# A change to a kernel

A Trainium2 kernel in Tile. Each change is traced through the code before it is run; then its result is given, and at the end why.

## The inputs

From the reference program:

~~~python
D_MODEL = 2048
BATCH = 1
SEQ = 1024
DEPTH = 1
GRID_W = 64
PLE_DIM = 256
D_ATTN = 1024
N_HEADS = 8
N_KV_HEADS = 2
HEAD_DIM = D_ATTN // N_HEADS
ROPE_THETA = 10000.0
Q_BLOCK = 128
D_SSM = 1024
SSM_GROUP = 16
N_SSM_GROUPS = D_SSM // SSM_GROUP
SSM_STATE = 64
DT_MIN = 0.001
DT_MAX = 0.1
D_MIX = D_ATTN + D_SSM
D_KV = N_KV_HEADS * HEAD_DIM
IN_SPLITS = (D_ATTN, D_KV, D_KV, D_ATTN, D_SSM, D_SSM)
D_IN = sum(IN_SPLITS)
EPS = 1e-6
kernel_name = "hybrid_gqa_axialrope_bis5_block"
~~~

The reference program's inputs, by name, type and shape:

~~~text
x: float32 [1, 1024, 2048]
p: float32 [1, 1, 1024, 256]
norm_mix: float32 [1, 2048]
w_in: float32 [1, 2048, 4608]
q_norm: float32 [1, 128]
k_norm: float32 [1, 128]
ssm_a_re: float32 [1, 2, 64, 64]
ssm_a_im: float32 [1, 2, 64, 64]
ssm_log_dt: float32 [1, 2, 64]
ssm_b_re: float32 [1, 2, 64, 64, 16]
ssm_b_im: float32 [1, 2, 64, 64, 16]
ssm_c_re: float32 [1, 2, 64, 16, 64]
ssm_c_im: float32 [1, 2, 64, 16, 64]
ssm_d: float32 [1, 1024]
w_glu: float32 [1, 1024, 2048]
b_glu: float32 [1, 2048]
w_out: float32 [1, 2048, 2048]
norm_ple: float32 [1, 2048]
w_ple_gate: float32 [1, 2048, 2048]
w_ple_proj: float32 [1, 256, 2048]
norm_final: float32 [2048]
~~~

## The kernel

This version passes the check below. Parts that the changes do not touch are left out, as marked.

~~~python
import math
from contextlib import ExitStack
import concourse.bass as bass
import concourse.tile as tile
from concourse import mybir
from concourse.masks import make_identity
from concourse._compat import with_exitstack
F32 = mybir.dt.float32
F32R = mybir.dt.float32r
I32 = mybir.dt.int32
ALU = mybir.AluOpType
AF = mybir.ActivationFunctionType
AX = mybir.AxisListType
SEQ = 1024
DM = 2048
KD = 16
# ... lines 17 to 20 left out
NG = 64
# ... lines 22 to 33 left out
class Lazy:
    def __init__(self, make):
        self.make, self.t = make, None
    def get(self):
        if self.t is None:
# ... lines 39 to 42 left out
def ssm_params(nc, pool, are, aim, ldt, sgn, prm_a, prm_b):
# ... lines 44 to 50 left out
    def tt(a, b, op, out=None, eng=nc.vector):
        out = new() if out is None else out
# ... lines 53 to 56 left out
    def ts(a, s1, op0, s2=None, op1=None, out=None):
        out = new() if out is None else out
        if s2 is None:
# ... lines 60 to 63 left out
    def stt(a, s, b, op0, op1, out=None):
        out = new() if out is None else out
# ... lines 66 to 69 left out
    def horner(x, coefs):
        acc = ts(x, coefs[-1], ALU.mult)
        for c in coefs[-2::-1]:
            acc = stt(acc, c, x, ALU.add, ALU.mult)
        return acc
# ... lines 75 to 98 left out
    def copy(out, a, eng=nc.vector):
        ops.append(lambda: eng.tensor_copy(g(out), g(a)))
    def power(re, im, k, rot):
        pl = nc.gpsimd
        n = 1 << k
        if k == 0:
            ops.append(lambda: pl.memset(prm_a[:, :, re], 1.0))
            ops.append(lambda: pl.memset(prm_a[:, :, im], 0.0))
            for c, r in ((re, 0), (im, 1)):
                copy(prm_a[:, :, c + 1], rot[:, r], pl)
            return
        sh = (128, NG, n)
        src = [prm_a[:, :, c : c + n] for c in (re, im)]
# ... lines 112 to 114 left out
        for o, x, op in ((0, 0, ALU.subtract), (1, 1, ALU.add)):
            tt(src[0], by[x], ALU.mult, t[0], pl)
            tt(src[1], by[1 - x], ALU.mult, t[1], pl)
# ... lines 118 to 132 left out
    half = ts(k, 0.5, ALU.mult)
    d = tt(half, rnd(half), ALU.subtract)
# ... lines 135 to 144 left out
    for _ in range(3):
        ph = cmul(ph, ph)
    rot = pair()
    copy(rot[:, 0], ph[:, 0])
    ts(ph[:, 1], sgn, ALU.mult, out=rot[:, 1])
    conj = pair()
    copy(conj[:, 0], ph[:, 0])
# ... lines 152 to 180 left out
    for n in range(T + 1):
        if n < T:
            for part, t in ((fw, T - 1 - n), (bw, n)):
                copy(cols(part, P_W + t, 8), e[part])
        if n > 0:
            c = cmul(e, conj)
            for part, t in ((fw, T - n), (bw, n - 1)):
                copy(cols(part, P_E + 8 + t, 8), c[part])
# ... lines 189 to 195 left out
class Kernel:
    NBIG = 33
    BUFS = {
        "W": 2, "tab": 1, "E": 1, "WT": 1, "r1": 1, "r2": 1, "vr": 1, "z": 1,
        "tz": 2, "tq": 2, "zz": 1, "t4": 1,
    }
    XRAW = ("tz", "tq", "zz", "t4")
# ... lines 203 to 205 left out
    def __init__(self, ctx, tc, ins, out):
        self.tc, self.nc, self.ctx = tc, tc.nc, ctx
        self.i, self.out = ins, out
        def pool(name, **kw):
            return ctx.enter_context(tc.tile_pool(name=name, **kw))
# ... lines 211 to 214 left out
        self.ps = pool("ps", bufs=1, space=bass.MemoryType.PSUM)
        self.dr = pool("dr", bufs=1, space=bass.MemoryType.DRAM)
        self.ncyc = 0
        self.bgs, self.fq, self.nt, self.paced = [], [], 0, False
    def bg(self, gen):
        self.bgs.append(gen)
    def tick(self):
# ... lines 222 to 227 left out
        if self.fq and self.fq[0][0] <= self.nt and (not self.paced or self.nt % 5 != 4):
# ... lines 229 to 232 left out
    def b4(self, name, shape=(128, SEQ), dt=F32):
        return self.big.tile(list(shape), dt, name=name, tag="big")
    def t2k(self, tag, shape=(128, 512), dt=F32):
        pool = self.sm if tag in self.XRAW else self.sp
        return pool.tile(list(shape), dt, name=tag, tag=tag, bufs=self.BUFS[tag])
    def cyc(self, tags=CYCLE):
        self.ncyc += 1
        return self.t2k(tags[(self.ncyc - 1) % len(tags)])
    def psA(self, name):
        return self.ps.tile([128, SEQ], F32, name=name, tag="A", bufs=2)
    def psC(self, name, shape=(128, 512)):
        return self.ps.tile(list(shape), F32, name=name, tag="C", bufs=4)
    @staticmethod
    def half(h):
        return slice(512 * h, 512 * h + 512)
    def split(self, H, L, src, scale=None):
        nc = self.nc
        if scale is None:
            nc.scalar.copy(H, src)
            nc.vector.tensor_tensor(L, src, H.bitcast(F32), ALU.subtract)
        else:
            nc.scalar.activation(H, src, AF.Copy, scale=scale)
            nc.vector.scalar_tensor_tensor(L, src, scale, H.bitcast(F32), ALU.mult, ALU.subtract)
    def split_pool(self, H, L, src):
        nc = self.nc
        nc.gpsimd.tensor_copy(H, src)
        nc.gpsimd.tensor_tensor(L, src, H.bitcast(F32), ALU.subtract)
    def rsqrt(self, ss, n, out, ev=None):
        nc = self.nc
        m = ss.shape[-1]
        w = self.t2k("tq", (128, 3, NH * T))
        v, r, t = w[:, 0, :m], w[:, 1, :m], w[:, 2, :m]
        if ev is None:
# ... lines 266 to 271 left out
        nc.vector.tensor_tensor(t, r, r, ALU.mult)
        nc.vector.tensor_tensor(t, t, v, ALU.mult)
        nc.vector.tensor_scalar(t, t, -0.5, 1.5, ALU.mult, ALU.add)
        nc.vector.tensor_tensor(out, r, t, ALU.mult)
    def colsum(self, sqs):
        pc = self.psC("cs")
        for i, sq in enumerate(sqs):
            for b in range(4):
                c, s = 4 * i + b, slice(128 * b, 128 * b + 128)
                self.nc.tensor.matmul(pc[:, c : c + 1], sq[:, s], self.ones[:, 0:1], start=True, stop=True)
        return pc[:, 0 : 4 * len(sqs)]
    def spread(self, cols):
        dg = self.t2k("tq", (128, 4, 128))
        for b in range(4):
            self.nc.vector.tensor_scalar(dg[:, b], self.ident, cols[:, b : b + 1], None, ALU.mult)
        return dg.rearrange("p b c -> p (b c)")
    def rows(self, dg):
        pc = self.psC("bc")
        self.nc.tensor.matmul(pc, self.ones, dg, start=True, stop=True)
        return pc
    def w_plan(self):
        q = []
        def tile_(w, nk):
            q.extend((w[:, 128 * j : 128 * min(j + 4, nk)], min(4, nk - j)) for j in range(0, nk, 4))
        w_in = self.i["w_in"]
        first = self.order[:2]
        for j in range(4):
            for kind, n in first:
                q.append((w_in[self.COL[kind] + n, :, self.half(j)], 4))
        for kind, n in self.order[2:]:
            tile_(w_in[self.COL[kind] + n], KD)
# ... lines 303 to 309 stand in the diff
        self.wi = 0
    def w_dma(self):
        src, k = self.wq[len(self.w_raw)]
        raw = self.wp.tile([128, 512], F32, name="wraw", tag="wraw", bufs=3)
        self.nc.sync.dma_start(raw[:, : k * 128], src)
        self.w_raw.append(raw)
    def w_split(self):
        n = len(self.w_hl)
        k = self.wq[n][1]
        H = self.wp.tile([128, 4, 128], F32R, name="wH", tag="wH", bufs=4)
        L = self.wp.tile([128, 4, 128], F32R, name="wL", tag="wL", bufs=4)
        self.split(H[:, :k], L[:, :k], self.w_raw[n].rearrange("p (k m) -> p k m", m=128)[:, :k])
        self.w_raw[n] = None
        self.w_hl.append((H, L))
    def w_next(self):
        n = self.wi
        while len(self.w_raw) < min(n + self.W_DMA + 1, self.w_end):
            while len(self.w_hl) < len(self.w_raw) - 2:
                self.w_split()
            self.w_dma()
        while len(self.w_hl) < min(n + self.W_SPLIT + 1, self.w_end):
            self.w_split()
        self.wi += 1
        r = self.w_hl[n]
        self.w_hl[n] = None
        return r
    def sw_plan(self):
        self.su = []
        for w, pairs, k0 in (
# ... lines 339 to 344 stand in the diff
        self.sr, self.shl, self.sg = {}, {}, 0
    def sw_dma(self, u, blocks):
        if u < len(self.su):
            for j in blocks:
                r = self.bk.tile([128, 512], F32, name="sraw", tag="sraw", bufs=6)
                self.nc.sync.dma_start(r, self.su[u][j])
                self.sr[u, j] = r
    def sw_sum(self, u, o, a, b, op):
        if o not in self.sr and isinstance(o[1], str):
            self.sr[o] = self.wp.tile([128, 512], F32, name="wraw", tag="wraw", bufs=3)
        eng = self.nc.vector if 18 <= u < 23 else self.nc.gpsimd
        eng.tensor_tensor(self.sr[o], self.sr[a], self.sr[b], op)
    def sw_prep(self, g):
        u, i = divmod(g, 7)
        if u >= len(self.su):
            return
        A11, A12, A21, A22, S1, S2 = ((u, j) for j in (0, 1, 2, 3, "s1", "s2"))
        src = (A11, A12, S2, A11, S1, A12, A22)[i]
        H = self.wp.tile([128, 4, 128], F32R, name="wH", tag="wH", bufs=4)
        L = self.wp.tile([128, 4, 128], F32R, name="wL", tag="wL", bufs=4)
        raw = self.sr[src].rearrange("p (k m) -> p k m", m=128)
        hp = self.ps.tile([128, 4, 128], F32, name="hp", tag="A", bufs=2)
        self.nc.scalar.copy(H, raw)
        self.nc.scalar.copy(hp, H.bitcast(F32))
        self.nc.vector.tensor_tensor(L, raw, hp, ALU.subtract)
        self.shl[g] = (H, L)
        if i == 0:
            self.sw_sum(u, S1, A21, A22, ALU.add)
            self.sw_sum(u, S2, S1, A11, ALU.subtract)
        elif i == 1:
            self.sw_sum(u, A11, A11, A21, ALU.subtract)
            del self.sr[A21]
        elif i == 2:
            self.sw_sum(u, A12, A12, S2, ALU.subtract)
            del self.sr[S2]
        elif i == 3:
            del self.sr[A11]
            self.sw_dma(u + 1, (0, 1))
        elif i == 4:
            del self.sr[S1]
        elif i == 5:
# ... lines 386 to 396 left out
    def consts(self):
# ... lines 398 to 401 left out
        self.g_ple = self.vec[:, 16:32]
        self.g_fin = self.vec[:, 32:48]
        self.b_glu = self.vec[:, 48:64]
        self.g_q = self.vec[:, 64:65]
        self.g_k = self.vec[:, 65:66]
        self.ident = c.tile([128, 128], F32, name="ident")
        make_identity(nc, self.ident)
        self.ones = c.tile([128, 128], F32, name="ones")
        nc.gpsimd.memset(self.ones, 1.0)
        self.dT = c.tile([64, NG], F32, name="dT")
        self.rope_t = c.tile([128, 2, 64], F32, name="rope_t")
        self.Bm = []
        for j in range(2):
            t = c.tile([128, 2, 2, 48], F32, name=f"Bm{j}")
            nc.gpsimd.memset(t, 0.0)
            self.Bm.append(t)
        self.rq = c.tile([128, NH * T], F32, name="rq")
        self.rqs = c.tile([128, NH * T], F32, name="rqs")
        self.rk = c.tile([128, T], F32, name="rk")
        self.ev = c.tile([128, T], F32, name="ev")
        self.xsq = c.tile([128, SEQ], F32, name="xsq")
    def scratch(self):
        def d(name, shape=(128, SEQ)):
            return self.dr.tile(list(shape), F32, name=name)
        self.d_u = [d(f"d_u{n}", (T, 128, C)) for n in range(8)]
        self.d_y = [d(f"d_y{n}", (T, 128, C)) for n in range(8)]
        self.d_ga = [d(f"d_ga{n}") for n in range(8)]
        self.d_gs = [d(f"d_gs{n}") for n in range(8)]
        self.d_q = [d(f"d_q{n}") for n in range(NH)]
        self.d_k = [d(f"d_k{n}") for n in range(NKV)]
        self.d_v = [d(f"d_v{n}") for n in range(NKV)]
        self.d_o = [d(f"d_o{n}") for n in range(NH)]
        self.d_y2 = [d(f"d_y2_{n}") for n in range(8)]
# ... lines 435 to 441 stand in the diff
        if k >= KD:
            return
        xt = self.xp.tile([128, SEQ], F32, name="xraw", tag="xraw", bufs=5)
        for s in [self.half(0), self.half(1)] if k == 0 else [slice(0, SEQ)]:
            self.nc.sync.dma_start(xt[:, s], self.i["xT"][k][:, s])
        self.xraw.append(xt)
    def x_split(self, k):
        H = self.b4(f"hH{k}", dt=F32R)
        L = self.b4(f"hL{k}", dt=F32R)
        self.hH.append(H)
        self.hL.append(L)
        for s in [self.half(0), self.half(1)] if k == 0 else [slice(0, SEQ)]:
            self.split(H[:, s], L[:, s], self.xraw[k][:, s], self.g_mix[:, k : k + 1])
    def x_sq(self, k):
        nc = self.nc
        xt = self.xraw[k]
        self.xraw[k] = None
        if k == 0:
            nc.scalar.activation(self.xsq, xt, AF.Square)
            return
        sq = self.xp.tile([128, SEQ], F32, name="xq", tag="xq", bufs=2)
        nc.scalar.activation(sq, xt, AF.Square)
        nc.vector.tensor_tensor(self.xsq, self.xsq, sq, ALU.add)
    def x_rstd(self):
        self.rstd = self.xsq
        pc = self.colsum([self.xsq[:, self.half(h)] for h in range(2)])
        yield
        self.rsqrt(pc, DM, self.rk)
        self.nc.vector.tensor_scalar(self.ev, pc, EPS / DM, EPS * EPS, ALU.mult, ALU.add)
        dg = [self.spread(self.rk[:, 4 * h : 4 * h + 4]) for h in range(2)]
        for _ in range(4):
            yield
        for h in range(2):
            r = self.rows(dg[h])
            self.nc.vector.tensor_copy(self.xsq[:, self.half(h)], r)
        yield
    def mm_k(self, ps, w, kk, k):
# ... lines 479 to 481 left out
        for h in range(2):
            s = self.half(h)
            nc.tensor.matmul(ps[h], H[:, kk, :], rH[:, s], start=(k == 0), stop=False)
            nc.tensor.matmul(ps[h], H[:, kk, :], rL[:, s], start=False, stop=False)
        for h in range(2):
            nc.tensor.matmul(ps[h], L[:, kk, :], rH[:, self.half(h)], start=False, stop=(k == KD - 1))
# ... lines 488 to 490 left out
    def inproj(self, kind, n, ps=None):
        ps = self.psA2(f"z{kind}{n}") if ps is None else ps
        for k in range(KD):
# ... lines 494 to 497 left out
        self.bg(getattr(self, "fin_" + kind)(n, ps))
    def evac(self, ps, h):
        z = self.t2k("tz")
        self.nc.vector.tensor_tensor(z, ps[h], self.rstd[:, self.half(h)], ALU.mult)
        return z, self.half(h)
# ... lines 503 to 520 left out
    def fin_v(self, j, ps):
        nc = self.nc
        zs = [self.evac(ps, h) for h in range(2)]
        for _ in range(8):
            yield
        os_ = []
        for z, s in zs:
# ... lines 528 to 530 left out
            o = self.t2k("tq")
            nc.scalar.copy(o, pc)
# ... lines 533 to 543 left out
    def rope(self, z, dst):
# ... lines 545 to 547 left out
        t2 = self.t2k("t4", (128, SEQ))
# ... lines 549 to 551 left out
        for _ in range(4):
            yield
        for h in range(2):
            s = self.half(h)
# ... lines 556 to 563 left out
    def evac_qk(self, ps, g):
        nc = self.nc
        z = self.t2k("zz", (128, SEQ))
        sq = [self.t2k("tq") for _ in range(2)]
        for h in range(2):
            nc.scalar.activation(z[:, self.half(h)], ps[h], AF.Copy, scale=g)
# ... lines 570 to 572 left out
    def fin_q(self, j, ps):
# ... lines 574 to 578 left out
        for _ in range(7):
# ... lines 580 to 590 left out
    def fin_k(self, j, ps):
        nc = self.nc
        z, sq = self.evac_qk(ps, self.g_k)
        for _ in range(7):
# ... lines 595 to 599 left out
        for _ in range(9):
            yield
        for h in range(2):
            s = self.half(h)
# ... lines 604 to 607 left out
    def params(self, pool):
        nc = self.nc
        src = {}
        for k in ("a_re", "a_im", "ldt"):
            src[k] = pool.tile([128, NG], F32, name=k)
            nc.sync.dma_start(src[k], self.i[k])
# ... lines 614 to 622 left out
        for n, op in enumerate(
            ssm_params(nc, pool, src["a_re"], src["a_im"], src["ldt"], sgn, prm_a, prm_b)
        ):
            if op == "table a":
                nc.sync.dma_start(self.d_pa, prm_a)
                for _ in range(12):
                    yield
            elif op == "table b":
# ... lines 631 to 645 left out
    def ssm_outer(self, dst, xr, xi, p1, p2):
        gp = self.nc.gpsimd
# ... lines 648 to 650 left out
        for out, x, pw in ((d, xr, p1), (tmp, xi, p2)):
            gp.tensor_tensor(out, x[:, :, None, :].to_broadcast(sh), pw[:, :, :, None].to_broadcast(sh), ALU.mult)
        gp.tensor_tensor(d, d, tmp, ALU.add)
    def ssm_E(self, b, pa, pb, bc):
        nc, gp, sm = self.nc, self.nc.gpsimd, self.sp
# ... lines 656 to 658 left out
        for out, x, c in ((bb, 0, P_C + 1), (bt, 1, P_C)):
            gp.tensor_tensor(
# ... lines 661 to 665 left out
        gp.tensor_tensor(bb, bb, bt, ALU.add)
        Bm = self.Bm[b % 2]
        src = bb.rearrange("p g r h -> p r g h")
        nc.scalar.copy(Bm[0:64, :, :, 0:16], src[0:64])
        nc.scalar.copy(Bm[64:128, :, :, 32:48], src[64:128])
        E = self.t2k("E", (128, 2, 2, 128))
        self.ssm_outer(E, bb[:, :, 0], bb[:, :, 1], pb[:, :, P_E + 8 : P_E + 24], pb[:, :, P_E : P_E + 16])
        return E
    def ssm_W(self, b, pa, pb, bc):
        sm, nc = self.sp, self.nc
        W = self.t2k("W", (128, 2, 2, 128))
        self.ssm_outer(W, bc[:, :, 2], bc[:, :, 3], pb[:, :, P_W : P_W + 16], pb[:, :, P_W + 8 : P_W + 24])
        tab = self.t2k("tab", (128, 2, 2, C))
# ... lines 679 to 686 left out
        for g in range(2):
            nc.scalar.activation(d0[:, g], self.ones, AF.Copy, scale=pa[:, g, P_RHO : P_RHO + 1])
        return W, tab, d0
    def ssm_WT(self, E):
# ... lines 691 to 695 left out
        WT = self.t2k("WT", (128, 2, 2, 128))
        nc.scalar.copy(WT, tr)
# ... lines 698 to 704 left out
    def ssm(self):
# ... lines 706 to 713 left out
        for _ in range(9):
            yield
        WT = self.ssm_WT(E)
        for _ in range(3):
# ... lines 718 to 723 left out
        for b in range(nb):
# ... lines 725 to 736 left out
            t1, t2, vr, z = (self.t2k(tag, sh) for tag in ("r1", "r2", "vr", "z"))
# ... lines 738 to 768 left out
            nc.scalar.copy(ks[0:16, :, 0 : T - 1, :], kp[0:16, :, 0 : T - 1, :])
            nc.scalar.copy(ks[32:48, :, 1:T, :], kp[32:48, :, 1:T, :])
# ... lines 771 to 774 left out
            u1, u2 = self.t2k("r1", sh), self.t2k("r2", sh)
            nc.vector.tensor_tensor(f4(u1), f4(z), cs, ALU.mult)
            nc.vector.tensor_tensor(f4(u2), f4(z), sn, ALU.mult)
            S = self.t2k("vr", sh)
            nc.vector.tensor_tensor(S[:, 0], u1[:, 0], u2[:, 1], ALU.subtract)
            nc.vector.tensor_tensor(S[:, 1], u1[:, 1], u2[:, 0], ALU.add)
# ... lines 781 to 787 left out
            for _ in range(2):
# ... lines 789 to 791 left out
            for g in range(2):
                src = kd[:, g, :]
                nc.sync.dma_start(M[:, g, :], bass.AP(kd.tensor, src.offset, [[16, T], [480, 16], [1, 128]]))
            for _ in range(2):
# ... lines 796 to 816 left out
            nc.scalar.copy(ys, Y)
# ... lines 818 to 824 left out
    def load_split(self, name, src, raw, pool=False):
        H, L = self.b4(name + "H", dt=F32R), self.b4(name + "L", dt=F32R)
        raw = self.t2k(raw, (128, SEQ))
        self.nc.sync.dma_start(raw, src)
        yield
        for h in range(2):
            yield
            s = self.half(h)
# ... lines 833 to 841 left out
    def attn_scores(self, b):
# ... lines 843 to 846 left out
        S = self.psA(f"S{h}_{t}")
        qs = slice(C * t, C * t + C)
        for n in range(2):
            s = self.half(n)
            nc.tensor.matmul(S[:, s], qH[:, qs], kH[:, s], start=True, stop=False)
            nc.tensor.matmul(S[:, s], qH[:, qs], kL[:, s], start=False, stop=False)
        for n in range(2):
            s = self.half(n)
# ... lines 855 to 862 left out
    def attn_exp(self, S, mx, col):
        P = self.b4(f"P{col}")
        self.nc.scalar.activation(
            P, S, AF.Exp, bias=mx[:, 1:2], scale=self.rqs[:, col : col + 1], accum_out=mx[:, 2:3]
        )
        return P, mx
    def attn_norm(self, P, mx):
        nc = self.nc
        nc.scalar.activation(P[:, 512:1024], P[:, 512:1024], AF.Copy, scale=mx[:, 3:4])
        nc.vector.tensor_scalar(P[:, 0:512], P[:, 0:512], mx[:, 3:4], None, ALU.mult)
    def attn_tr(self, P, PT, bi):
        nc = self.nc
        for hf in range(2):
            pc = self.psC("ptr", (128, 4, 128))
            for b in range(4):
                nc.tensor.transpose(pc[:, b], P[:, 512 * hf + 128 * b : 512 * hf + 128 * b + 128], self.ident)
            H, L = PT[hf]
            o = slice(128 * bi, 128 * bi + 128)
            nc.scalar.copy(H[:, :, o], pc)
            nc.vector.tensor_tensor(L[:, :, o], pc, H[:, :, o].bitcast(F32), ALU.subtract)
    def attn_pv(self, o, PT, h, hf):
        nc = self.nc
        vH, vL = self.att[f"v{h // REP}"]
        H, L = PT[hf]
        for k in range(4):
            kt = 4 * hf + k
            ks = slice(128 * kt, 128 * kt + 128)
            nc.tensor.matmul(o, vH[:, ks], H[:, k], start=(kt == 0), stop=False)
            nc.tensor.matmul(o, vH[:, ks], L[:, k], start=False, stop=False)
            nc.tensor.matmul(o, vL[:, ks], H[:, k], start=False, stop=(kt == 7))
# ... lines 893 to 906 left out
    def attention(self):
# ... lines 908 to 910 left out
        for b in range(NB + 4):
            if b < NB:
                h, t = b // T, b % T
                if t == 1 and h + 1 < NH:
                    self.bg(self.attn_next(h + 1))
# ... lines 916 to 923 left out
            if 0 <= c < NB:
                if c % 2 == 0:
                    PT[c // 2] = [
                        (self.b4("PTH", (128, 4, 256), F32R), self.b4("PTL", (128, 4, 256), F32R)) for _ in range(2)
# ... lines 928 to 939 left out
                self.attn_pv(self.o_ps, PT[c // 2], h, c % 2)
                if c % 2 == 1:
                    del PT[c // 2]
                    ga = self.att[f"ga{h}"]
                    s = slice(256 * pr, 256 * pr + 256)
                    nc.vector.tensor_tensor(ga[:, s], self.o_ps, ga[:, s], ALU.mult)
                    if pr == 3:
                        nc.sync.dma_start(self.d_o[h], ga)
            self.tick()
    def hl(self, name):
        return self.b4(name, (128, 2, 512), F32R)
    def put(self, X, key, src, gain=None, pool=False, wait=6):
        x = self.hl("st")
        self.nc.sync.dma_start(x[:, 1].bitcast(F32), src)
        self.fq.append((self.nt + wait, X, key, x, gain, pool))
    def fill(self, X, key, x, gain, pool):
        if pool:
            self.split_pool(x[:, 0], x[:, 1], x[:, 1].bitcast(F32))
        else:
            self.split(x[:, 0], x[:, 1], x[:, 1].bitcast(F32), gain)
        X[key] = (x[:, 0], x[:, 1])
    def y_prep(self, js, tiles):
        nc = self.nc
        for t, j in zip(tiles, js):
            nc.sync.dma_start(t.rearrange("p (t c) -> p t c", t=8), self.d_y[j].rearrange("t f c -> f t c"))
        for _ in range(5):
            yield
        for t in tiles:
            nc.scalar.activation(t, t, AF.Gelu_apprx_tanh)
        yield
        yield
# ... lines 971 to 978 stand in the diff
            two = four()
            for i in range(2):
                for t, s_ in zip(two[i], src_parts(src[k + 4 * i], len(two[i]))):
# ... lines 982 to 987 stand in the diff
            gp.tensor_tensor(b[1], b[3], b[1], ALU.subtract)
            yield
            gp.tensor_tensor(b[3], b[3], b[0], ALU.subtract)
            yield
            gp.tensor_tensor(b[2], b[2], b[3], ALU.subtract)
            for _ in range(lag):
                yield
            for i in range(2):
                for t, d_ in zip(two[i], src_parts(self.d_t[s][k][i], len(two[i]))):
                    self.nc.sync.dma_start(d_, t)
    def four_cyc(self):
        return [[self.cyc(), self.cyc()] for _ in range(2)]
    def four_sm(self):
        return [[self.t2k(tag, (128, SEQ))] for tag in ("zz", "t4")]
    def put_product(self, X, i, s, src, share=False, **kw):
        for k in range(4):
            a = {
                0: src[k][:, 0:512],
                1: src[k + 4][:, 0:512],
                2: self.d_t[s][k][1][:, 512:1024],
                3: self.d_t[s][k][0][:, 512:1024],
                4: self.d_t[s][k][0][:, 0:512],
                5: src[k + 4][:, 512:1024],
                6: self.d_t[s][k][1][:, 0:512],
# ... lines 1012 to 1017 stand in the diff
        for i in range(7):
            H, L = self.sw_next()
            ps = self.psC("pr")
            for k in range(4):
                while (i, k) not in X:
                    assert self.fq
                    self.tick()
                x = X[i, k]
                nc.tensor.matmul(ps, H[:, k], x[0], start=(k == 0), stop=False)
                nc.tensor.matmul(ps, H[:, k], x[1], start=False, stop=False)
                nc.tensor.matmul(ps, L[:, k], x[0], start=False, stop=(k == 3))
                self.tick()
            thread.send(ps)
            if i == 3 and nxt is not None:
                next(nxt)
            hook(i)
    def later(self, n, *dmas):
        for _ in range(n):
            yield
        for dst, src in dmas:
            self.nc.sync.dma_start(dst, src)
    def u_glu(self, n):
        nc = self.nc
        h0, h1 = self.half(0), self.half(1)
        bv, bg = self.b_glu[:, n : n + 1], self.b_glu[:, n + 8 : n + 9]
        def v(x):
            return x.rearrange("p (t c) -> p t c", t=4)
        def rev(x):
            return v(x)[:, ::-1, :]
        gs = self.bk.tile([128, SEQ], F32, name="cx", tag="cx", bufs=4)
        nc.sync.dma_start(gs, self.d_gs[n])
        ps = yield
        u1 = self.t2k("tz")
        nc.scalar.copy(u1, ps)
        ps = yield
        v0 = self.t2k("tq")
        nc.vector.scalar_tensor_tensor(v0, ps, bv, u1, ALU.add, ALU.add)
        nc.gpsimd.tensor_tensor(v(v0), v(v0), rev(gs[:, h0]), ALU.mult)
        ps = yield
        nc.vector.tensor_tensor(u1, ps, u1, ALU.add)
        ps = yield
        u2 = self.t2k("tz")
        nc.vector.tensor_tensor(u2, ps, u1, ALU.add)
        ps = yield
        g1 = self.t2k("tq")
        nc.vector.tensor_tensor(g1, ps, u2, ALU.add)
        nc.vector.scalar_tensor_tensor(u1, ps, bv, u1, ALU.add, ALU.add)
        def half_1():
            yield
            nc.scalar.activation(g1, g1, AF.Sigmoid, bias=bg)
            yield
            nc.gpsimd.tensor_tensor(v(g1), v(g1), rev(gs[:, h1]), ALU.mult)
            for _ in range(5):
                yield
            nc.vector.tensor_tensor(v(gs[:, h1]), rev(u1), rev(g1), ALU.mult)
        def half_0():
            yield
            nc.scalar.activation(u2, u2, AF.Sigmoid, bias=bg)
            yield
            yield
            nc.vector.tensor_tensor(v(gs[:, h0]), rev(v0), rev(u2), ALU.mult)
            for _ in range(5):
                yield
            nc.sync.dma_start(self.d_ms[n], gs)
        self.bg(half_1())
        ps = yield
        nc.vector.tensor_tensor(u1, ps, u1, ALU.add)
        ps = yield
        nc.vector.tensor_tensor(u2, ps, u2, ALU.add)
        self.bg(half_0())
        yield
    def u_out(self, m, src, dst, sq):
        nc = self.nc
        h0, h1 = self.half(0), self.half(1)
        r = []
        for j in range(2):
            t = self.bk.tile([128, SEQ], F32, name="cx", tag="cx", bufs=4)
            nc.sync.dma_start(t, src[2 * m + j])
# ... lines 1096 to 1098 left out
        def done(x, h, ps):
            self.bg(close(x, h, ps))
        def close(x, h, ps):
            for _ in range(3):
# ... lines 1103 to 1105 left out
                return
            yield
            yield
            acc = self.xsq[:, h]
            if m == 0 and x is r[0 if h is h0 else 1]:
                nc.scalar.activation(acc, x[:, h], AF.Square)
            else:
                s2 = self.t2k("tq")
                nc.scalar.activation(s2, x[:, h], AF.Square)
                yield
                nc.gpsimd.tensor_tensor(acc, acc, s2, ALU.add)
        ps = yield
        u1 = self.t2k("tz")
        nc.scalar.copy(u1, ps)
        add(r[0], h0, u1)
        ps = yield
        done(r[0], h0, ps)
        ps = yield
        nc.vector.tensor_tensor(u1, ps, u1, ALU.add)
        ps = yield
        u2 = self.t2k("tz")
        nc.vector.tensor_tensor(u2, ps, u1, ALU.add)
        add(r[1], h1, u2)
        add(r[1], h0, u2)
        ps = yield
        nc.vector.tensor_tensor(u1, ps, u1, ALU.add)
        add(r[0], h1, u1)
        done(r[1], h1, ps)
        ps = yield
        done(r[0], h1, ps)
        self.bg(self.later(8, (dst[2 * m], r[0])))
        ps = yield
# ... lines 1138 to 1144 stand in the diff
                H, L = self.w_next()
            while k not in xs:
                assert self.bgs or self.fq
                self.tick()
            x = xs[k]
            nc.tensor.matmul(ps, H[:, k % 4], x[0], start=(k == 0), stop=False)
            nc.tensor.matmul(ps, H[:, k % 4], x[1], start=False, stop=False)
# ... lines 1152 to 1174 stand in the diff
            nc.scalar.activation(self.rk[:, 0:1], self.ones[:, 0:1], AF.Sqrt)
        nc.vector.tensor_tensor(t, pp, t, ALU.mult)
        eng = nc.vector if last else nc.gpsimd
        eng.tensor_tensor(hp, ho, t, ALU.add)
        if last:
            self.last_sq = self.t2k("tq")
            nc.scalar.activation(self.last_sq, hp, AF.Square)
            return
        yield
        if n == 0:
            nc.scalar.activation(acc, hp, AF.Square)
        else:
            s2 = self.t2k("tq")
            nc.scalar.activation(s2, hp, AF.Square)
            nc.gpsimd.tensor_tensor(acc, acc, s2, ALU.add)
        if hf == 1 and n % 3 == 2:
            nc.scalar.activation(hp, hp, AF.Copy, scale=self.g_fin[:, n : n + 1])
    def finish(self, hf, hs, acc):
        nc = self.nc
        if hf == 0:
            for _ in range(5):
                yield
        pc = self.colsum([acc])
        if hf == 1:
            part = self.t2k("tq", (128, 4))
            nc.vector.tensor_scalar(part, pc, 1.0, None, ALU.mult)
            pc = self.colsum([self.last_sq])
            nc.vector.tensor_tensor(part, pc, part, ALU.add)
            pc = part
        yield
        yield
        self.rsqrt(pc, DM, self.rk[:, 0:4])
        dg = self.spread(self.rk[:, 0:4])
        for _ in range(5):
            yield
        r = self.rows(dg)
        nc.scalar.copy(acc, r)
        for n in range(16):
            g = self.g_fin[:, n : n + 1]
            if hf == 1 and n % 3 == 2:
                nc.gpsimd.tensor_tensor(hs[n], hs[n], acc, ALU.mult)
            else:
                nc.vector.scalar_tensor_tensor(hs[n], hs[n], g, r if hf == 1 else acc, ALU.mult, ALU.mult)
            if hf == 0:
                self.bg(self.later(4, (self.out[n][:, self.half(hf)], hs[n])))
                yield
                yield
                continue
            eng = nc.scalar if n % 2 else nc.sync
            eng.dma_start(self.out[n][:, self.half(hf)], hs[n])
    def p_load(self, hf, pT):
        raw = []
        for k in range(2):
            t = self.bk.tile([128, 512], F32, name="cx", tag="cx", bufs=4)
            self.nc.sync.dma_start(t, self.i["pT"][k][:, self.half(hf)])
            raw.append(t)
        yield
        yield
        for k in range(2):
            H, L = (self.bk.tile([128, 512], F32R, name="sraw", tag="sraw", bufs=6) for _ in range(2))
            self.split(H, L, raw[k])
            pT[k] = (H, L)
# ... lines 1237 to 1268 stand in the diff
        xT = [self.i["xT"][n] for n in range(KD)]
        stages = [
# ... lines 1271 to 1280 stand in the diff
            def hook(i):
                if n == 0 and i == 0:
# ... lines 1283 to 1320 stand in the diff
        [("k", 0), ("k", 1), ("v", 0), ("v", 1)] + [("q", j) for j in range(NH)],
        [("ga", j) for j in range(8)] + [("gs", j) for j in range(4)],
    ):
        order += [_a, _b]
    order += [("gs", j) for j in range(4, 8)]
    def run(self):
        self.hH, self.hL, self.xraw, self.att = [], [], [], {}
        self.consts()
        self.scratch()
        self.w_plan()
        self.sw_plan()
        first = [self.psA2("zf0"), self.psA2("zf1")]
        xpool = self.tc.tile_pool(name="xp", bufs=1)
        self.xp = xpool.__enter__()
        self.w_dma()
        self.x_dma(0)
        self.w_dma()
        self.x_dma(1)
        self.x_dma(2)
        self.x_dma(3)
        self.w_split()
        self.x_split(0)
        self.w_split()
        self.x_split(1)
        self.x_sq(0)
        for k in range(KD):
            if k % 4 == 0:
                w = [self.w_next(), self.w_next()]
            for n in range(2):
                self.mm_k(first[n], w[n], k % 4, k)
            self.x_dma(k + 4)
            if k + 2 < KD:
                self.x_split(k + 2)
            if k + 1 < KD:
# ... lines 1355 to 1362 left out
        for k in range(KD):
# ... lines 1364 to 1366 left out
            if k == 10:
                self.bg(params)
            if k == 1:
                self.bg(self.x_rstd())
            if k == 8:
                for n in range(2):
                    self.bg(getattr(self, "fin_" + self.order[n][0])(self.order[n][1], first[n]))
            self.tick()
        self.bg(getattr(self, "fin_" + kind)(j, third))
        for i, (kind, j) in enumerate(self.order[3:]):
            if i == 5:
# ... lines 1378 to 1382 left out
                self.bg(self.ssm_gen)
            if i == len(self.order) - 4:
                assert self.ssm_gen not in self.bgs
                self.bg(self.attn_first())
                self.bg(self.y_prep((6, 7), [self.b4("y6"), self.b4("y7")]))
            elif i >= len(self.order) - 7:
                m = 2 * (i - len(self.order) + 7)
                self.bg(self.y_prep((m, m + 1), [self.t2k("zz", (128, SEQ)), self.t2k("t4", (128, SEQ))]))
            self.inproj(kind, j)
        self.drain()
        X = {}
        NB = NH * T
        for b in self.attention():
            if b == 3:
                tm = self.t_make(0, self.d_y2, self.four_cyc, 4, 4)
                self.bg(tm)
            elif b == NB - 6:
                assert tm not in self.bgs
                ssm_pool.__exit__(None, None, None)
                self.bk = self.ctx.enter_context(self.tc.tile_pool(name="bk", bufs=1))
                self.put_product(X, 0, 0, self.d_y2, pool=True, wait=2)
                self.sw_dma(0, range(4))
            elif b == NB - 4 or b == NB - 2:
                self.put_product(X, (b - NB + 6) // 2, 0, self.d_y2, pool=True, wait=2)
            elif b == NB:
                self.put_product(X, 3, 0, self.d_y2, wait=2)
            elif b == NB + 1:
                self.put_product(X, 4, 0, self.d_y2, wait=2)
            elif b == NB + 2:
                self.sw_prep(0)
            elif b == NB + 3:
                self.sw_prep(1)
        self.put_product(X, 5, 0, self.d_y2, wait=6)
# ... lines 1416 to 1421 left out
def layout(inputs):
    import numpy as np
    a = {k: np.asarray(v) for k, v in inputs.items()}
    def tok(m):
        d = m.shape[-1]
        return m.reshape(C, T, d).transpose(2, 1, 0).reshape(d // 128, 128, SEQ)
# ... lines 1428 to 1436 left out
    r["pT"] = tok(a["p"][0, 0])
# ... lines 1438 to 1440 left out
    r["w_gate"] = w(a["w_ple_gate"][0])
# ... lines 1442 to 1471 left out
def unlayout(o):
    import numpy as np
    return np.ascontiguousarray(o.reshape(DM, T, C).transpose(2, 1, 0).reshape(1, SEQ, DM))
_INS = ["xT", "pT", "w_in", "w_glu", "w_out", "w_gate", "w_proj", "vec", "dT", "a_re", "a_im", "ldt", "bc", "rope"]
def kernel(**inputs):
# ... lines 1477 to 1489 left out
    out = nc.dram_tensor("out_0_dram", (KD, 128, SEQ), _mybir.dt.float32, kind="ExternalOutput").ap()
# ... lines 1491 to 1494 left out
~~~

## The check

Each version is built for the chip and then run in the instruction-level simulator with its race detector on. The run must end, and the outputs must be finite and agree with the reference within bounds. A version can fail by a data race, a semaphore race, a deadlock, NaN or inf, wrong values, a read of memory that it has not written, or a refusal by the build. The simulator fills memory that was never written with NaN and refuses most reads of bytes that still belong to an earlier tile. Tile gives a tile its slot at its first write; tiles of one tag take their slots in the order in which the code first writes them, while other ready work may be reordered; a deadlock over slots is found when the kernel is built. The race detector takes semaphore waits and drains, with what follows from them, as order. Queue order serves between TensorE's matmuls and transposes, except in the row-tile case below; on another engine it does not order a compute instruction's write after an earlier compute instruction's read, whatever the distance. It also counts as data races, when nothing orders them, two engines on one PSUM bank and 32-partition quadrant, reads included; two matmuls from different row tiles of one tiling mode into one bank and quadrant; and two Pool instructions in which different Q7 cores both read or both write the same 16 partitions, the cores being counted from each operand's start partition. A wait on an engine's compute instruction covers its earlier compute instructions. Most reads of SBUF or PSUM bytes last written under another tensor's name are refused, padding included.

## Change 1, to the kernel above

~~~diff
--- before.py
+++ after.py
@@ -303,7 +303,7 @@
         self.w_end = len(q)
         for _ in range(2):
             for n in range(16):
-                tile_(self.i["w_gate"][n], 16)
+                tile_(self.i["w_gate"][n][:, 1024:], 8)
                 tile_(self.i["w_proj"][n], 2)
         self.wq = q
         self.w_raw, self.w_hl = [], []
@@ -339,6 +339,7 @@
             (self.i["w_glu"], [(n, n + 8) for n in range(8)], 0),
             (self.i["w_out"], [(2 * m, 2 * m + 1) for m in range(8)], 0),
             (self.i["w_out"], [(2 * m, 2 * m + 1) for m in range(8)], 8),
+            (self.i["w_gate"], [(2 * m, 2 * m + 1) for m in range(8)], 0),
         ):
             for pr in pairs:
                 self.su.append([w[n][:, 128 * k : 128 * k + 512] for n in pr for k in (k0, k0 + 4)])
@@ -435,7 +436,8 @@
         self.d_ms = [d(f"d_ms{n}") for n in range(8)]
         self.d_p = [d(f"d_p{n}") for n in range(KD)]
         self.d_h = [d(f"d_h{n}") for n in range(KD)]
-        self.d_t = [[d(f"d_t{s}_{k}", (2, 128, SEQ)) for k in range(4)] for s in range(3)]
+        self.d_t = [[d(f"d_t{s}_{k}", (2, 128, SEQ)) for k in range(4)] for s in range(4)]
+        self.d_g = [d(f"d_g{n}") for n in range(KD)]
         self.d_pa = d("d_pa", (128, NG, NPA))
         self.d_pb = d("d_pb", (128, NG, NPB))
     def x_dma(self, k):
@@ -971,8 +973,10 @@
         for t, j in zip(tiles, js):
             nc.sync.dma_start(self.d_y2[j][:, 0:512], t[:, 512:1024])
             nc.sync.dma_start(self.d_y2[j][:, 512:1024], t[:, 0:512])
-    def t_make(self, s, src, four, k_wait, lag):
+    def t_make(self, s, src, four, k_wait, lag, gain=None):
         gp = self.nc.gpsimd
+        for _ in range(13 if gain is not None else 0):
+            yield
         def src_parts(a, n):
             return [a] if n == 1 else [a[:, self.half(0)], a[:, self.half(1)]]
         for k in range(4):
@@ -982,6 +986,12 @@
                     self.nc.sync.dma_start(t, s_)
             b = [x for p in two for t in p for x in ([t] if len(p) == 2 else [t[:, self.half(0)], t[:, self.half(1)]])]
             for _ in range(k_wait):
+                yield
+            if gain is not None:
+                for i in range(2):
+                    kt = k + 4 * i
+                    self.nc.scalar.activation(two[i][0], two[i][0], AF.Copy, scale=gain[:, kt : kt + 1])
+                yield
                 yield
             gp.tensor_tensor(b[0], b[1], b[0], ALU.subtract)
             yield
@@ -1012,6 +1022,9 @@
             }[i]
             if share:
                 kw["pool"] = (4 * i + k) % 7 == 6
+            if s == 3 and i in (0, 1, 5):
+                kt = k + 4 * (i > 0)
+                kw["gain"] = self.g_ple[:, kt : kt + 1]
             self.put(X, (i, k), a, **kw)
     def unit(self, X, thread, nxt, hook):
         nc = self.nc
@@ -1138,7 +1151,31 @@
         done(r[1], h0, ps)
         self.bg(self.later(8, (dst[2 * m + 1], r[1])))
         yield
-    def mm_half(self, ps, nk, xs, each=None):
+    def u_gate(self, m):
+        nc = self.nc
+        h0, h1 = self.half(0), self.half(1)
+        r = [self.bk.tile([128, SEQ], F32, name="cx", tag="cx", bufs=4) for _ in range(2)]
+        ps = yield
+        u1 = self.t2k("tz")
+        nc.scalar.copy(u1, ps)
+        ps = yield
+        nc.vector.tensor_tensor(r[0][:, h0], ps, u1, ALU.add)
+        ps = yield
+        nc.vector.tensor_tensor(u1, ps, u1, ALU.add)
+        ps = yield
+        u2 = self.t2k("tz")
+        nc.vector.tensor_tensor(u2, ps, u1, ALU.add)
+        ps = yield
+        nc.vector.tensor_tensor(u1, ps, u1, ALU.add)
+        nc.vector.tensor_tensor(r[1][:, h1], ps, u2, ALU.add)
+        ps = yield
+        nc.vector.tensor_tensor(r[0][:, h1], ps, u1, ALU.add)
+        self.bg(self.later(8, (self.d_g[2 * m], r[0])))
+        ps = yield
+        nc.vector.tensor_tensor(r[1][:, h0], ps, u2, ALU.add)
+        self.bg(self.later(8, (self.d_g[2 * m + 1], r[1])))
+        yield
+    def mm_half(self, ps, nk, xs):
         nc = self.nc
         for k in range(nk):
             if k % 4 == 0:
@@ -1152,23 +1189,22 @@
             nc.tensor.matmul(ps, L[:, k % 4], x[0], start=False, stop=(k == nk - 1))
             if k % 2:
                 self.tick()
-                if each:
-                    each(k)
     def h_rstd(self):
-        for _ in range(3):
+        for _ in range(8):
             yield
         pc = self.colsum([self.xsq[:, self.half(h)] for h in range(2)])
         yield
         self.rsqrt(pc, DM, self.rk[:, 0:8])
         dg = [self.spread(self.rk[:, 4 * h : 4 * h + 4]) for h in range(2)]
-        for _ in range(4):
+        for _ in range(10):
             yield
         for h in range(2):
             self.nc.scalar.copy(self.xsq[:, self.half(h)], self.rows(dg[h]))
-    def fin_g(self, hf, n, pg, pp, ho, hp, acc):
+    def fin_g(self, hf, n, pg, pp, ho, gp, hp, acc):
         nc = self.nc
         t = self.t2k("tz")
-        nc.vector.tensor_tensor(t, pg, self.xsq[:, self.half(hf)], ALU.mult)
+        nc.vector.tensor_tensor(t, pg, gp, ALU.add)
+        nc.vector.tensor_tensor(t, t, self.xsq[:, self.half(hf)], ALU.mult)
         nc.scalar.activation(t, t, AF.Sigmoid)
         last = hf == 1 and n == 15
         if last:
@@ -1237,32 +1273,34 @@
             yield
     def put_h(self, hg, hf, ks, wait=4):
         for k in ks:
-            self.put(hg, k, self.d_h[k][:, self.half(hf)], self.g_ple[:, k : k + 1], wait=wait)
-    def gate(self, hf, hg, nhg):
+            self.put(hg, k - 8, self.d_h[k][:, self.half(hf)], self.g_ple[:, k : k + 1], wait=wait)
+    def gate(self, hf, hg, pT, nxt):
         nc = self.nc
         sl = self.half(hf)
-        hs, pT = [], {}
+        hs = []
         acc = self.t2k(("zz", "t4")[hf])
-        self.bg(self.p_load(hf, pT))
+        def load(n):
+            x = self.bk.tile([128, 2, 512], F32, name="cx", tag="cx", bufs=4)
+            nc.sync.dma_start(x[:, 0], self.d_h[n][:, sl])
+            nc.sync.dma_start(x[:, 1], self.d_g[n][:, sl])
+            return x
+        x = load(0)
         for n in range(16):
             if n % 2 == 0:
                 hp = self.b4(f"h{hf}_{n}", (128, 2, 512))
             pg = self.psC("pg")
-            ho = self.bk.tile([128, 512], F32, name="cx", tag="cx", bufs=4)
-            nc.sync.dma_start(ho, self.d_h[n][:, sl])
-            if hf == 0 and n == 0:
-                self.bg(self.h_rstd())
-            if hf == 0 and 12 <= n < 15:
-                self.put_h(nhg, 1, range(3 * n - 36, 3 * n - 33))
-            if hf == 0 and n == 15:
-                self.mm_half(pg, 16, hg, lambda k: k < 15 and self.put_h(nhg, 1, [9 + k // 2], wait=3))
-            else:
-                self.mm_half(pg, 16, hg)
+            if hf == 0 and n == 13:
+                self.put_h(nxt[0], 1, range(8, 16))
+            y = load(n + 1) if n < 15 else None
+            self.mm_half(pg, 8, hg)
             pp = self.psC("pp")
             self.mm_half(pp, 2, pT)
             hs.append(hp[:, n % 2])
-            self.bg(self.fin_g(hf, n, pg, pp, ho, hs[n], acc))
-        if hf == 1:
+            self.bg(self.fin_g(hf, n, pg, pp, x[:, 0], x[:, 1], hs[n], acc))
+            x = y
+        if hf == 0:
+            self.bg(self.p_load(1, nxt[1]))
+        else:
             self.drain()
         self.bg(self.finish(hf, hs, acc))
     def back(self, X):
@@ -1271,10 +1309,11 @@
             (self.d_y2, self.u_glu),
             (self.d_o, lambda m: self.u_out(m, xT, self.d_p, False)),
             (self.d_ms, lambda m: self.u_out(m, self.d_p, self.d_h, True)),
+            (self.d_h, self.u_gate),
         ]
-        hg = {}
+        hg, pT = {}, {}
         self.paced = True
-        units = [(s, u, stages[s][1](u)) for s in range(3) for u in range(8)]
+        units = [(s, u, stages[s][1](u)) for s in range(4) for u in range(8)]
         next(units[0][2])
         nX = {}
         for n, (s, u, thread) in enumerate(units):
@@ -1283,38 +1322,40 @@
                     self.put_product(X, 6, 0, self.d_y2)
                 if u < 7:
                     if u == 6 and i == 6:
-                        if s < 2:
+                        if s < 3:
                             self.put_product(nX, 0, s + 1, stages[s + 1][0])
                         else:
                             self.w_end = len(self.wq)
                             self.w_dma()
-                            self.put_h(hg, 0, range(5))
-                elif s < 2:
+                            self.put_h(hg, 0, range(8, 13))
+                elif s < 3:
                     if i < 6:
-                        self.put_product(nX, i + 1, s + 1, stages[s + 1][0], wait=8, share=True)
+                        self.put_product(nX, i + 1, s + 1, stages[s + 1][0], wait=8)
                 else:
-                    if i < 2:
-                        if i == 1:
-                            self.w_dma()
-                            self.w_dma()
-                        self.put_h(hg, 0, range(5 + 4 * i, 9 + 4 * i), wait=8)
-                    elif i == 2:
-                        self.put_h(hg, 0, [13], wait=8)
+                    if i == 0:
+                        self.put_h(hg, 0, range(13, 16), wait=8)
+                    elif i == 1:
+                        self.w_dma()
+                        self.w_dma()
                     elif i == 5:
                         for _ in range(2):
                             self.w_split()
+                        self.bg(self.p_load(0, pT))
             if u == 1 and s < 2:
                 self.bg(self.t_make(s + 1, stages[s + 1][0], self.four_sm, 14, 8))
+            elif u == 3 and s == 2:
+                self.bg(self.t_make(3, self.d_h, self.four_sm, 12, 6, self.g_ple))
+            elif u == 1 and s == 3:
+                self.bg(self.h_rstd())
             self.unit(X, thread, units[n + 1][2] if n + 1 < len(units) else None, hook)
             if u == 7:
                 X, nX = nX, {}
-        self.paced = False
         while self.bgs:
             self.tick()
-        self.put_h(hg, 0, [14, 15], wait=3)
-        nhg = {}
-        self.gate(0, hg, nhg)
-        self.gate(1, nhg, None)
+        self.paced = False
+        nxt = ({}, {})
+        self.gate(0, hg, pT, nxt)
+        self.gate(1, *nxt, None)
     COL = {"q": 0, "k": 8, "v": 10, "ga": 12, "u": 20, "gs": 28}
     order = [("u", j) for j in range(8)]
     for _a, _b in zip(
~~~

### Trace

1. Hunks in order.
- `w_plan`: each gate row now queues 2 loads (columns 1024:2048) plus 1 `w_proj` load.
- `sw_plan`: 8 more units on `w_gate`, k0=0, so 32 units.
- `scratch`: `d_t` gets s=3; new DRAM `d_g`.
- `t_make`: optional `gain`, 13 leading yields, an in-place scaling, two more yields.
- `put_product`: gain for s==3, i in (0,1,5).
- new `u_gate`: tags cx, tz, PSUM C.
- `mm_half`: loses `each`.
- `h_rstd`: longer waits. `fin_g`: takes `gp`.
- `put_h`: keys k-8. `gate`: loads h and g halves into one cx tile, takes `pT`.
- `back`: a fourth stage, p_load and h_rstd moved, `share` dropped.

2. Weight stream. `w_gate[n][:, 1024:]` with nk=8 gives slices 0:512 and 512:1024, i.e. k blocks 8..15. `mm_half(pg, 8, hg)` calls `w_next` at k=0 and 4; `mm_half(pp, 2, pT)` once. That is 3 per n against 3 queued. Keys: `put_h` stores k-8 for k=8..15, hence 0..7, beside blocks 8..15. Consistent for n=0, 7 and 15.

3. Strassen units. For m=0 the pair is (0,1), with A11=w[0] k0..3, A12=w[0] k4..7, A21, A22 from w[1]. The right side is d_h[0..7]. Products 0, 1, 5 take src[k], src[k+4], src[k+4]; `kt = k + 4 * (i > 0)` gives k, k+4, k+4. Products 2, 3, 4, 6 come from `d_t[3]`, scaled in `t_make` with kt=k+4i, the same index as `src[k + 4 * i]`. `kw["gain"]` is set anew for each k and reaches `split` through `put`/`fill`; `pool` is absent, so the gain is not lost in `split_pool`.

4. Does `u_gate` combine as the other threads do? `u_glu` gives: top h0 = P0+P1; u1 = P0+P2; u2 = u1+P3; u1 += P4; bottom h1 = P4+u2; top h1 = u1+P5; bottom h0 = u2+P6. `u_gate` writes r0h0=P1+u1(P0), u1+=P2, u2=P3+u1, u1+=P4, r1h1=P4+u2, r0h1=P5+u1, r1h0=P6+u2. Equal, and all four halves are written before the `later(8)` stores. There are 7 `ps = yield` and a final yield: one `next` and 7 sends land on the last one, with no StopIteration. Each DVE instruction has one PSUM input and one SBUF input, which the Trainium skill's PSUM page allows (two would read zeros).

5. Does `t_make(3, self.d_h, ...)` read d_h before its store is traced? It starts before stage 2 unit 3. Most of `tick` is left out; assume each generator advances once per tick. A unit has 28 ticks. d_h[5] is registered after unit 2's last send and stored at tick 9 of unit 3; d_h[4] at tick 5. Thirteen yields put k=0 (d_h[0], d_h[4]) at tick 14. One k costs 12+2+3+6=23 ticks, so k=1 is at 37, k=2 at 60, k=3 at 83. d_h[6] is registered at tick 24 and stored by 33; d_h[7] by 37. All are written first, and the dependency on the DRAM tiles then follows.

6. Is `d_t[3]` stored before it is read? k=3 stores at tick 106. The first reader is product 2, at hook(1) of unit 7, after 112+8=120 ticks. That leaves 14 ticks under the assumption. Product 0 at hook(6) of unit 6 reads only src. A narrow margin, but ordered on the stated reading.

7. zz and t4 (one slot each): the earlier t_make(2) starts at unit 9 and needs about 100 ticks, so it ends in unit 12. t_make(3) starts at unit 19. `acc` takes zz only in the gate. No overlap.

8. Big slots, 33. Stage 3's X holds 28. Five `put_h` at hook(6) of unit 6 make 33. The other three come at hook(0) of unit 7, after product 0's four tiles have had their last matmul traced. In the gate: 8 hg + 7 hp + 8 next = 23 at n=13. Nothing waits on later work.

9. `h_rstd` at stage 3 unit 1. xsq is finished by the `close` generators of stage 2 unit 7, which need a handful of ticks; unit 0 of stage 3 gives 28, then 8 more yields. The two `dg` tiles fill both tq slots across 10 yields; does another tq tile start meanwhile? `u_gate` uses tz only and no `close` runs, so no. xsq is overwritten by `rows`, then read only in `fin_g`, which applies it after `tensor_tensor(t, pg, gp, ALU.add)`. The factor belongs to both halves of the contraction, so the value is right.

10. tz, two slots: u1 is last read at product 5 and u2 at product 6. The next unit's u1 takes u1's slot and its u2 comes at product 3, well after.

11. cx, four slots of 4 KiB; [128,2,512] is the same size. `u_gate` holds two per unit, first written at products 1 and 4; its stores are traced within 9 ticks. p_load(0) takes two in unit 31 after product 5, when unit 30's stores are long traced. Gate 1 order: x12..x15 of hf 0, load(0), load(1), then p_load's two. load(0) and load(1) replace x12 and x13, whose `fin_g` is traced; p_load's two follow x14 and x15, and fin_g(15) stands before p_load in `bgs`. load(2) at n=1 waits either for p_load's tiles, already split, or for fin_g(0), which does not depend on load(2). No cycle.

12. sraw, six slots: pT of half 0 holds four. p_load(1) needs four and is queued after the last `mm_half(pp, 2, pT)`, so the wait is on traced readers. At the first use of `nxt[1]`, `mm_half` ticks while `bgs` is non-empty; the assert holds. pT of half 0 is filled by the end of `while self.bgs`.

13. wraw, three slots: S1, S2 of unit 31 and w_raw 0..2. At hook(1) the last w_dma may wait for S1, whose reader is prep 4. The lookahead in `sw_next` is left out; nothing printed closes a cycle.

14. d_g reads: `load(n)` runs after the drain loop, so d_g[0..15] are stored in program order beforehand. `later` for d_g[15] is among `bgs`. DRAM to SBUF order is by completion semaphore from the tile dependency, as the Trainium skill's DMA page requires.

15. PSUM C, four slots: `pr`, plus `colsum` and `rows` tiles inside ticks, each in its own bank, read right after. In the gate, pg and pp of n and n+1 make four; fin_g(n) is traced at the first tick of n+1. Accumulation groups never share a bank.

16. Weighing: no fault found. The riskiest new access is the read of d_h[4..7] by `t_make` while stage 2 still produces d_h, and the `d_t[3]` reads 14 ticks after the last store. `for _ in range(13 if gain is not None else 0)` with 23 ticks per k closes the first, on the left-out `tick`. The forecast is a pass.

Verdict before the run: it passes the check (chance of passing: 84 in 100).

### Result

The version passed the check. It also gave the right result on a Trainium2 chip.

## Why change 1 passed

A near version produced NaN or inf:

~~~text
NonfiniteError: d_h4_182 has 131072 nan elements, 100%
~~~

From that version to this one:

~~~diff
--- before.py
+++ after.py
@@ -976,4 +976,6 @@
     def t_make(self, s, src, four, k_wait, lag, gain=None):
         gp = self.nc.gpsimd
+        for _ in range(13 if gain is not None else 0):
+            yield
         def src_parts(a, n):
             return [a] if n == 1 else [a[:, self.half(0)], a[:, self.half(1)]]
~~~

The easiest place to break is the first load of `t_make(3, self.d_h, ...)`. It is queued before unit 3 of stage 2 and at k=0 reads d_h[0] and d_h[4]. d_h[4] comes from unit 2 by `self.bg(self.later(8, (dst[2 * m], r[0])))`, registered at product 5. With one advance per tick (the body of `tick` is partly left out) its store is traced at tick 5 of unit 3. Tile orders a read only after writes already traced, so a load traced earlier has nothing to wait for.

`for _ in range(13 if gain is not None else 0)` moves that load to tick 14. With 23 ticks per k, d_h[5], d_h[6] and d_h[7] are stored at ticks 9, 33 and 37 and loaded at 37, 60 and 83.

The near version lacks only this wait. Its load falls at tick 1, and the message reports `d_h4_182 has 131072 nan elements, 100%`: 128 × 1024, the whole tile, never written at that point. The message does not name the reader, but the lines that differ only delay this generator, whose one read of `d_h[4]` is this load. The rule is the check's: never-written memory holds NaN. That trace order settles what a read depends on is the code's and Tile's behaviour.

The trace in hindsight. Step 5 decided it; its ticks 5, 14, 33 and 37 and its 23 per k recount correctly, as do 106 against 120 in step 6. The near version's NaN in d_h4 fits the tick count. A false step: 15, "Accumulation groups never share a bank". `colsum` writes `pc[:, c : c + 1]` with `start=True, stop=True`, four or eight one-matmul groups in one tile. They are not open together and nothing accumulates later, so this is harmless. The same step's "read right after" is not exact either: the `colsum` tile is read one yield later in `h_rstd`, and in `finish` two yields later for `hf == 0`; the pass shows no harm from it. Steps 5 and 6 rest on the left-out body of `tick`, step 9 partly on the left-out part of `close`, step 13 on the left-out lookahead of `sw_next`. The pass settles the doubts on slots and order for this build, including the 14-tick margin.

To carry over. When a background generator starts reading DRAM tiles that a pipelined stage is still producing, count ticks from each tile's delayed store to its first load: a load traced before the store gets no dependency and reads unwritten memory.
